# A change to a kernel

A Trainium2 kernel in raw Bass. Each change is traced through the code before it is run; then its result is given, and at the end why.

## The inputs

From the reference program:

~~~python
D_MODEL = 1024
BATCH = 1
SEQ = 256
DEPTH = 2
SSM_GROUP = 16
SSM_GROUPS = 32
SSM_WIDTH = SSM_GROUP * SSM_GROUPS
SSM_STATE = 64
N_HEADS = 8
HEAD_DIM = 64
V_DIM = 2 * HEAD_DIM
QK_WIDTH = N_HEADS * 2 * HEAD_DIM
ATTN_WIDTH = N_HEADS * V_DIM
Q_BLOCK = 128
ROPE_THETA = 10000.0
IN_COLS = SSM_WIDTH + 2 * QK_WIDTH + ATTN_WIDTH + 2 * D_MODEL
SPLITS = [SSM_WIDTH,
          SSM_WIDTH + QK_WIDTH,
          SSM_WIDTH + 2 * QK_WIDTH,
          SSM_WIDTH + 2 * QK_WIDTH + ATTN_WIDTH,
          SSM_WIDTH + 2 * QK_WIDTH + ATTN_WIDTH + D_MODEL]
D_FF = 2816
N_EXPERTS = 8
TOP_K = 2
N_DENSE = (DEPTH + 1) // 2
N_MOE = DEPTH // 2
EPS = 1e-6
SUBLN_EPS = 1e-5
kernel_name = 'hybrid_s5_diffattn_moe_trunk'
~~~

The reference program's inputs, by name, type and shape:

~~~text
x: float32 [1, 256, 1024]
positions: int32 [1, 256]
mix_norm: float32 [2, 1024]
w_in: float32 [2, 1024, 5632]
ssm_lambda_re: float32 [2, 32, 64]
ssm_lambda_im: float32 [2, 32, 64]
ssm_log_dt: float32 [2, 32]
ssm_b_re: float32 [2, 32, 64, 16]
ssm_b_im: float32 [2, 32, 64, 16]
ssm_c_re: float32 [2, 32, 16, 64]
ssm_c_im: float32 [2, 32, 16, 64]
ssm_d: float32 [2, 32, 16]
w_glu: float32 [2, 512, 512]
b_glu: float32 [2, 512]
lambda_q1: float32 [2, 64]
lambda_k1: float32 [2, 64]
lambda_q2: float32 [2, 64]
lambda_k2: float32 [2, 64]
subln: float32 [2, 128]
w_proj_ssm: float32 [2, 512, 1024]
w_proj_attn: float32 [2, 1024, 1024]
w_out: float32 [2, 1024, 1024]
ffn_norm: float32 [2, 1024]
dense_w_gate: float32 [1, 1024, 2816]
dense_w_up: float32 [1, 1024, 2816]
dense_w_down: float32 [1, 2816, 1024]
router_w: float32 [1, 1024, 8]
moe_w_gate: float32 [1, 8, 1024, 2816]
moe_w_up: float32 [1, 8, 1024, 2816]
moe_w_down: float32 [1, 8, 2816, 1024]
final_norm: float32 [1024]
~~~

## The kernel

This version passes the check below. Parts that the changes do not touch are left out, as marked.

~~~python
import math
from contextlib import ExitStack
import numpy as np
import concourse.bass as bass
from concourse import mybir
F32 = mybir.dt.float32
F32R = mybir.dt.float32r
BF16 = mybir.dt.bfloat16
I32 = mybir.dt.int32
U32 = mybir.dt.uint32
ALU = mybir.AluOpType
ACT = mybir.ActivationFunctionType
AX_X = mybir.AxisListType.X
P = 128
SEQ, D, DEPTH = 256, 1024, 2
NT = SEQ // P
# ... lines 17 to 26 left out
FF, EXPERTS = 2816, 8
FB = 256
NJ = FF // FB
# ... lines 30 to 33 left out
MAX_ROUNDS = EXPERTS + 3
# ... lines 35 to 39 left out
SEG = 33
# ... lines 41 to 69 left out
FFN_SLOTS = [("g", 0), ("u", 0)]
# ... lines 71 to 74 left out
NB = 6
ROUND_SLOTS = [(w, 0, h) for w in "gu" for h in range(2)]
# ... lines 77 to 81 left out
LAST_UP = [ROUND_AT["u" if j < NB - 1 else "gu", j, 1] for j in range(NB)]
# ... lines 83 to 128 left out
TR = []
for _l in range(DEPTH):
# ... lines 131 to 136 left out
                TR += [(_l, _w, 2 * _h), (_l, _w, 2 * _h + 1)]
    TR += [(_l, "h2", g) for g in range(4)]
    if _l == 0:
# ... lines 140 to 146 stand in the diff
    ctx = ExitStack()
    with ctx:
        here = [(nc.sbuf_base + 63) // 64 * 64]
        def at(name, shape, dt, addr):
            return nc.alloc_sbuf_tensor_at(name, list(shape), dt, offset=addr)
# ... lines 152 to 164 left out
        def sem(name):
            return ctx.enter_context(nc.semaphore(name))
# ... lines 167 to 219 left out
        a_u, a_yh, a_yl = room(4096), room(4096), room(4096)
# ... lines 221 to 229 left out
        xn = at("x_normed", [P, NT, D], F32, a_v)
# ... lines 231 to 267 left out
        aTl = at("actT_lo", [P, 2, 2, SEQ], F32R, a_yh)
# ... lines 269 to 273 left out
        bTl = at("eactT_lo", [P, 2, 4, P], F32R, a_hT + 4096)
        rawx = at("w_raw_more", [P, 1, SLOT], F32, a_tab + 8192)
        whx = [at("w_hi_more0", [P, 1, SLOT], F32R, a_rr), at("w_hi_more1", [P, 1, SLOT], F32R, a_tab + 16384)]
# ... lines 277 to 282 stand in the diff
        xnm = at("x_normed_mid", [P, NT, D], BF16, a_att + 2048)
        xnl = at("x_normed_lo", [P, NT, D], BF16, a_hT + 8192)
        ST = at("selectT", [P, SEQ], F32R, a_att + 1024)
        gfin = at("final_gain", [P, D], F32, a_u)
        outt = at("out_tok", [P, NT, D], F32, a_k)
        mp = [a_tab]
        def rt(name, shape, dt=F32):
            a = mp[0]
            mp[0] += size(shape, dt)
            return at(name, shape, dt, a)
        rw = rt("router_w", [P, KD, EXPERTS])
        rwh = rt("router_w_hi", [P, KD, EXPERTS], F32R)
        rwl = rt("router_w_lo", [P, KD, EXPERTS], F32R)
        lgT = rt("logits_by_expert", [P, SEQ])
# ... lines 297 to 299 left out
        topf = rt("top_at_f", [P, NT, 8])
        five = rt("per_expert", [P, 1 + 2 * NT, 8])
        iota8, placed, G = five[:, 0], five[:, 1:1 + NT], five[:, 1 + NT:]
# ... lines 303 to 306 left out
        g1 = rt("gate_first", [P, NT])
        g2 = rt("gate_second", [P, NT])
# ... lines 309 to 312 left out
        belowf = rt("below_f", [P, P])
        ones = rt("ones", [P, P])
        cnt = rt("expert_counts", [P, 8])
        over = rt("over", [P, 8])
        overc = rt("over_cum", [P, 8])
        ohr = rt("over_round", [P, 3, 8])
        prod = rt("over_prod", [P, 3, 1 + 2 * NT, 8])
        picked = rt("over_picked", [P, 3, 1 + 2 * NT])
        placeR = rt("round_place", [P, NT, 12])
        gateR = rt("round_gate", [P, NT, 12])
        eF = rt("round_expert_f", [P, 12])
        eI = rt("round_expert", [P, 12], I32)
        rF = rt("rounds_f", [P, 2])
# ... lines 326 to 331 stand in the diff
        def su(name, shape, dt=F32):
            a = sp_[0]
# ... lines 334 to 355 left out
        def bank(b):
            return PS[:, b, :]
        s_raw = [sem(f"raw_landed{p}") for p in range(NR)]
        s_hi, s_lo, s_used = sem("w_hi_ready"), sem("w_lo_ready"), sem("w_used")
        s_x0, s_cols, s_c, s_b = sem("x_landed"), sem("columns_landed"), sem("c_landed"), sem("b_landed")
        s_lam = sem("lambda_rows_landed")
        s_gf, s_rw, s_out = sem("final_gain_landed"), sem("router_landed"), sem("out_stored")
        s_pool, s_dve, s_actc = sem("pool_step"), sem("dve_step"), sem("act_step")
        s_const = sem("constants_ready")
        s_q1, s_lams, s_lame = sem("decay_angle_ready"), sem("lambda_sums_ready"), sem("lambda_exp_ready")
        s_ang, s_trig, s_dt = sem("angles_ready"), sem("trig_ready"), sem("dt_ready")
        s_bl, s_e, s_tmz, s_tm = sem("b_powers_ready"), sem("c_powers_ready"), sem("direct_zeroed"), sem("direct_landed")
        s_u4, s_zt = sem("u_lags_landed"), sem("z_landed")
        s_of, s_ss, s_rstd, s_xn = sem("out_times_gain"), sem("norm_sum"), sem("norm_rstd_ready"), sem("x_normed_ready")
        s_gr, s_xf, s_ft = sem("gain_row_landed"), sem("x_summed"), sem("dense_down_written")
        s_tr, s_thi = sem("tr_written"), sem("tr_hi_taken")
        s_trf = [sem("tr_free_even"), sem("tr_free_odd")]
        s_acc, s_accA, s_accV = sem("acc_written"), sem("acc_taken_act"), sem("acc_taken_dve")
        s_rope = sem("roped")
        s_bu, s_buf, s_rot = sem("bu_written"), sem("bu_taken"), sem("turned_back")
        s_yc, s_yv = sem("y_products"), sem("y_taken")
        s_gsq, s_gin, s_gth, s_yg, s_ygh, s_ygl = (sem("gelu_square"), sem("gelu_inner"), sem("gelu_tanh_ready"),
                                                   sem("gelu_ready"), sem("yS_hi_ready"), sem("yS_lo_ready"))
        s_sc, s_nb, s_ex, s_w = sem("scores_written"), sem("exp_bias_ready"), sem("exp_ready"), sem("attn_w_ready")
        s_osq, s_ors, s_on = sem("o_squared"), sem("o_rstd_ready"), sem("o_normed")
        s_m = sem("m_ready")
        s_alo = sem("actT_lo_ready")
        s_gu, s_sg, s_act = sem("gate_up_written"), sem("silu_ready"), sem("act_ready")
        s_lg, s_route = sem("exp_second_ready"), sem("routed")
        s_M = sem("choices_ready")
        s_rwh, s_rwl = sem("router_w_hi_ready"), sem("router_w_lo_ready")
# ... lines 387 to 392 stand in the diff
        s_one, s_grow = sem("one_row_ready"), sem("first_gain_spread")
        s_w4, s_turn = sem("block_turn_ready"), sem("turns_ready")
        R_TR = len(ROUND_TR)
        TR0 = len(TR)
        USED_MIX, USED_FFN = 15, 2 * NJ - 1
        GU0 = NJ
        USED0, USED_ROUND = 2 * USED_MIX + USED_FFN, SEG - NB
# ... lines 400 to 403 left out
        def used(seg, i, r=None):
            if seg in (0, 2):
# ... lines 406 to 410 left out
                mine = sum(1 for k in range(i + 1) if slot_block(k)[1] != slot_block(k)[2] - 1)
                return s_used, (0 if seg == 0 else USED_MIX + USED_FFN) + mine
            if seg == 1:
                kind, j = FFN_SLOTS[i]
# ... lines 415 to 421 left out
            mine = sum(1 for k in range(i + 1) if k not in LAST_UP)
# ... lines 423 to 435 left out
        def freed(n, r=None):
            if r is None:
                return s_trf[n % 2], n // 2 + 1
            return s_trf[n % 2], r * (R_TR // 2) + (n // 2 + 1)
# ... lines 440 to 459 left out
        def act_split(act, seg, i, r=None, ahead=False):
# ... lines 461 to 477 left out
            nc.scalar.activation(split_of(seg, i)[0], raw_of(seg, i), ACT.Copy).then_inc(s_hi, 1)
        def dve_split(dve, seg, i, r=None, ahead=False):
            dve.wait_ge(s_hi, nslot(seg, i + (SEG + 1 if ahead else 1), r))
            h, l_ = split_of(seg, i)
            nc.vector.tensor_tensor(l_, raw_of(seg, i), h.bitcast(F32), ALU.subtract).then_inc(s_lo, 1)
# ... lines 483 to 492 left out
        class Own:
            def __init__(self, eng, s):
                self.eng, self.s, self.n, self.r, self.per = eng, s, 0, None, 0
            def do(self, ins):
                ins.then_inc(self.s, 1)
                self.n += 1
            def settle(self):
                if self.r is None:
# ... lines 501 to 506 stand in the diff
            stream = t["stream"]
            def load(seg, i, src, r=None, ahead=False):
# ... lines 509 to 518 left out
            def load_gain(n):
                sp.dma_start(grow[:, :], t["gain_rows"][n:n + 1, :].to_broadcast([P, D])).then_inc(s_gr, 16)
# ... lines 521 to 539 left out
            def shift_direct(l):
                sp.wait_ge(s_tmz, l + 1)
                sp.wait_ge(*freed(TR_AT[l, "tT", 0]))
# ... lines 543 to 571 left out
            sp.wait_ge(s_route, 1)
            rounds = sp.value_load(rI[0:1, 0:1], min_val=EXPERTS, max_val=MAX_ROUNDS)
# ... lines 574 to 588 left out
        def start_turns(own, l, V=nc.vector):
# ... lines 590 to 597 left out
        def double_turns(own, n, V=nc.vector, scratch=None):
# ... lines 599 to 613 left out
        def _(pool):
# ... lines 615 to 664 left out
            own.do(nc.gpsimd.tensor_copy(iota8[:, :], iotai[:, 0:8]))
            own.do(nc.gpsimd.affine_select(out=belowf[:, :], in_=belowf[:, :], compare_op=ALU.is_gt, fill=0.0,
                                           base=0, pattern=[[1, P]], channel_multiplier=-1))
            own.settle()
# ... lines 669 to 674 stand in the diff
            own = Own(act, s_actc)
            act.dma_start(grow[0:1, :], t["gain_rows"][0:1, :]).then_inc(s_gr, 16)
            act.dma_start(cols[:, :], t["columns"]).then_inc(s_cols, 16)
            act.dma_start(rows_[:, :], t["rows"].to_broadcast([P, 4 * DEPTH * HD])).then_inc(s_lam, 16)
            def norm_sum(q, c, ready, dst):
                cs = slice(c * 512, (c + 1) * 512)
                act.wait_ge(*ready)
                nc.scalar.activation(dst[:, cs], x[:, q, cs], ACT.Square, scale=D ** -0.5,
# ... lines 683 to 689 left out
            def norm_hi(l, which, groups=range(4)):
                for g in groups:
# ... lines 692 to 694 left out
                    nc.scalar.activation(hTh[:, 4 * kh:4 * kh + 4, q * P:(q + 1) * P],
                                         bank(norm_bank(l, which, g)).rearrange("p (k n) -> p k n", n=P), ACT.Copy).then_inc(s_thi, 1)
# ... lines 697 to 715 left out
            for l in range(DEPTH):
# ... lines 717 to 725 left out
                for s in range(SEG):
                    if s == 2:
                        if l:
                            act.wait_ge(s_zt, 16 * 32)
                        for q in range(2):
                            act.wait_ge(s_acc, 2 * B0 + q + 1)
                            nc.scalar.activation(uS[:, :, 2 * q:2 * q + 2, :].rearrange("p i c k -> p i (c k)"),
                                                 bank(q).rearrange("p (n i) -> p i n", i=LAGS), ACT.Copy).then_inc(s_accA, 1)
# ... lines 734 to 740 left out
                    if s in (12, 14):
                        b = 5 + (s - 12) // 2
                        for q in range(NT):
                            act.wait_ge(s_acc, 2 * (B0 + b) + q + 1)
                            nc.scalar.activation(v[:, q, (b - 5) * 512:(b - 4) * 512],
                                                 bank(2 * PAIR_OF[b] + q), ACT.Copy).then_inc(s_accA, 1)
# ... lines 747 to 763 left out
                    if 0 <= s - 17 < HEADS:
                        act.wait_ge(*freed(TR_AT[l, "o", s - 17]))
# ... lines 766 to 783 left out
                    if s == Z_LANDED_AT:
                        act.wait_ge(s_zt, 16 * 32 * (l + 1))
                        nc.scalar.activation(by_block(ySh), by_lag(zT), ACT.Copy, scale=0.5).then_inc(s_ygh, 1)
                    if s in (6, 8, 10, 12):
                        b = (s - 4) // 2
                        dst = qT if b < 3 else kT
                        for q in range(NT):
# ... lines 791 to 793 left out
                            nc.scalar.activation(dst[:, h0:h0 + 4, q * P:(q + 1) * P],
                                                 bank(4 + n % 2).rearrange("p (h n) -> p h n", h=4), ACT.Copy).then_inc(s_trf[n % 2], 1)
                    if 0 <= s - 15 < HEADS:
# ... lines 797 to 800 left out
                        for q in range(NT):
                            n, off = (q + 1) * P, q * P
                            for c in range(2):
                                src = bank(2 + c)[:, (1 - q) * 256:(1 - q) * 256 + n]
                                i = nc.scalar.activation(prob[:, c, off:off + n], src, ACT.Exp, scale=SCALE,
                                                         bias=nb[:, 2 * q + c:2 * q + c + 1],
                                                         accum_out=sm[:, 2 * q + c:2 * q + c + 1])
                        i.then_inc(s_ex, 1)
                    if s == 22:
                        act.wait_ge(s_yg, l + 1)
                        nc.scalar.activation(by_block(ySh), by_lag(zT), ACT.Copy, scale=0.25).then_inc(s_ygh, 1)
                    if s in (28, 30):
                        for g in (s - 28, s - 27):
                            n = TR_AT[l, "mT", g]
                            act.wait_ge(s_tr, n + 1)
                            nc.scalar.activation(hTh[:, 2 * g:2 * g + 2, :],
                                                 bank(4 + n % 2).rearrange("p (k n) -> p k n", k=2), ACT.Copy,
# ... lines 818 to 825 left out
                if l == 1:
                    act.wait_ge(s_ss, 16)
                    act.dma_start(gfin[:, :], t["final_norm"].rearrange("(o d) -> o d", o=1).to_broadcast([P, D])).then_inc(s_gf, 16)
                if l == 0:
                    split_ahead(act_split, act, seg, SEG - 1)
                    for j in range(NJ):
# ... lines 832 to 835 left out
                        if j:
                            act.wait_ge(s_act, j)
# ... lines 838 to 841 left out
                        act.wait_ge(s_act, j + 1)
                        nc.scalar.activation(aTh[:, j % 2], act_t[:, :].rearrange("p (k n) -> p k n", k=2),
                                             ACT.Copy).then_inc(s_thi, 1)
# ... lines 845 to 850 left out
                    norm_sum(1, 1, (s_xf, 4), outsq[1])
                    norm_hi(1, 0, [1, 2, 3])
            act.wait_ge(s_rw, 16)
            nc.scalar.activation(rwh[:, :, :], rw[:, :, :], ACT.Copy).then_inc(s_rwh, 1)
            for i in range(RAHEAD):
                act_split(act, 3, i, PROLOGUE)
            def hs_hi(b, g):
                nc.scalar.activation(hsh[:, 4 * g:4 * g + 4, :], b.rearrange("p (k n) -> p k n", n=P), ACT.Copy).then_inc(s_hsh, 1)
# ... lines 859 to 861 left out
            for q in range(NT):
                nc.scalar.activation(xnh[:, q, :], xn[:, q, :], ACT.Copy).then_inc(s_xh, 1)
            for g in range(2):
                act.wait_ge(s_hsw, g + 1)
                hs_hi(bank(2 + g), g)
            act.wait_ge(s_route, 1)
            rounds = act.value_load(rI[0:1, 0:1], min_val=EXPERTS, max_val=MAX_ROUNDS)
            last_round = act.value_load(rI[0:1, 1:2], min_val=EXPERTS - 1, max_val=MAX_ROUNDS - 1)
            def act_round(r, first, last=False):
                def written(name):
                    n = TR0 + ROUND_TR.index(name)
                    act.wait_ge(s_tr, r * R_TR + (n + 1))
                    return bank(4 + n % 2)
                def act_hi(j):
                    b, n = written(f"act{j}"), block_width(j)
                    nc.scalar.activation(bTh[:, j % 2, 0:n // P, :], b[:, 0:n].rearrange("p (k n) -> p k n", n=P),
                                         ACT.Copy).then_inc(s_thi, 1)
                for i in range(SEG):
                    if i in (29, 31):
                        act_hi(4 + (i - 29) // 2)
                    if i in (30, 31) and not last:
# ... lines 883 to 886 left out
                    if first and i in MID_AT:
                        q = MID_AT.index(i)
                        act.wait_ge(s_xr, q + 1)
                        nc.scalar.activation(xnm[:, q, :], xn[:, q, :], ACT.Copy).then_inc(s_xm, 1)
                    if i in (7, 13, 19, 25):
                        act_hi((i - 7) // 6)
                    if i in LAST_UP:
                        j = LAST_UP.index(i)
                        n = block_width(j)
                        act.wait_ge(s_gu, r * NB + (GU0 + j + 1))
                        act.wait_ge(s_act, r * NB + (GU0 + j))
                        nc.scalar.activation(moe_sg[:, 0:n], bank(2 + 4 * (j % 2))[:, 0:n], ACT.Silu).then_inc(s_sg, 1)
                for c in range(2):
                    if c == 0:
# ... lines 901 to 907 stand in the diff
            act_round(last_round, False, last=True)
            for k, (q, c, _) in enumerate(SCATTERS):
                norm_sum(q, c, (s_xf, 4 + k + 1), outsq[2 * q])
            act.wait_ge(s_rstd, NT * 4 + 2)
            act.wait_ge(s_of, 2)
            nc.scalar.activation(outt[:, 1, :], outt[:, 1, :], ACT.Copy, scale=rstd[:, 1:2]).then_inc(s_fin, 1)
# ... lines 914 to 916 left out
        def _(dve):
# ... lines 918 to 926 left out
            def row_scale(n, q):
                dve.wait_ge(s_rstd, NT * n + q + 1)
                own.settle()
                for c in range(2):
                    cs = slice(c * 512, (c + 1) * 512)
                    V.tensor_scalar(xn[:, q, cs], xn[:, q, cs], rstd[:, q:q + 1], None, ALU.mult).then_inc(s_xn, 1)
# ... lines 933 to 1031 left out
            def b_powers(l, part):
# ... lines 1033 to 1039 left out
                if part == 0:
# ... lines 1041 to 1043 left out
                    V.tensor_tensor(Bl[l][:, 0], x1, x2, ALU.subtract).then_inc(s_bl, 1)
# ... lines 1045 to 1085 left out
            def norm_lo(l, which, g):
                n = TR_AT[l, ("h1", "h2")[which], g]
                q, kh = g // 2, g % 2
                dve.wait_ge(s_thi, thi[0] + ((0, 2, 1, 3).index(g) if (l, which) == (0, 0) else g) + 1)
                at_ = (slice(None), slice(4 * kh, 4 * kh + 4), slice(q * P, (q + 1) * P))
                V.tensor_tensor(hTl[at_], bank(norm_bank(l, which, g)).rearrange("p (k n) -> p k n", n=P), hTh[at_].bitcast(F32),
                                ALU.subtract).then_inc(s_trf[n % 2], 1)
# ... lines 1093 to 1144 left out
            def out_block(l, b, tiles=range(NT)):
                pair, cs = PAIR_OF[b], slice(block_column(b), block_column(b) + 512)
                for q in tiles:
                    dve.wait_ge(s_acc, acc_count(l, b, q))
                    src = bank(2 * pair + q)
                    if b < WO0:
                        g_ = gs if b < PA0 else ga
# ... lines 1152 to 1168 left out
            for l in range(DEPTH):
# ... lines 1170 to 1178 left out
                for s in range(SEG):
# ... lines 1180 to 1238 left out
                    if s == Z_LANDED_AT:
                        dve.wait_ge(s_ygh, 2 * l + 1)
                        V.scalar_tensor_tensor(by_block(ySl), by_lag(zT), 0.5, by_block(ySh).bitcast(F32),
                                               ALU.mult, ALU.subtract).then_inc(s_ygl, 1)
# ... lines 1243 to 1258 left out
                    if s == 23:
                        dve.wait_ge(s_ygh, 2 * (l + 1))
                        V.scalar_tensor_tensor(by_block(ySl), by_lag(zT), 0.25, by_block(ySh).bitcast(F32), ALU.mult,
                                               ALU.subtract).then_inc(s_ygl, 1)
# ... lines 1263 to 1297 left out
                if l == 0:
                    split_ahead(dve_split, dve, seg, SEG - 1)
                    for j in range(NJ):
# ... lines 1301 to 1307 left out
                        V.tensor_tensor(act_t[:, :], sg[:, :], bank(gate_bank(j) + 1), ALU.mult).then_inc(s_act, 1)
# ... lines 1309 to 1320 left out
                        V.tensor_tensor(aTl[:, j % 2].rearrange("p k n -> p (k n)"), act_t[:, :],
                                        aTh[:, j % 2].rearrange("p k n -> p (k n)").bitcast(F32),
                                        ALU.subtract).then_inc(s_alo, 1)
                    split_ahead(dve_split, dve, 1, SEG - 2)
                    def dense_sum(q, c):
# ... lines 1326 to 1328 left out
                        i.then_inc(s_xf, 1)
# ... lines 1330 to 1342 left out
            V.tensor_tensor(rwl[:, :, :], rw[:, :, :], rwh[:, :, :].bitcast(F32), ALU.subtract).then_inc(s_rwl, 1)
            dve_split(dve, 3, 0, PROLOGUE)
            def select(first=False):
                own.settle()
                if first:
                    for q in range(NT):
                        V.tensor_scalar(S0[:, q, :], iota128[:, :], pcol[:, q:q + 1], None, ALU.is_equal).then_inc(s_S0, 1)
# ... lines 1350 to 1357 left out
            V.tensor_copy(lgT[0:EXPERTS, :], bank(4 + n % 2)[0:EXPERTS, 0:SEQ]).then_inc(s_trf[n % 2], 1)
# ... lines 1359 to 1361 left out
            dve.wait_ge(*freed(n))
# ... lines 1363 to 1369 left out
            V.tensor_tensor(ex2[:, :], top[:, :, 1], top[:, :, 0], ALU.subtract).then_inc(s_lg, 1)
# ... lines 1371 to 1395 left out
            dve.wait_ge(*freed(n))
# ... lines 1397 to 1431 left out
            V.tensor_copy(rI[:, :], rF[:, :]).then_inc(s_route, 1)
            dve.wait_ge(s_route, 1)
            rounds = dve.value_load(rI[0:1, 0:1], min_val=EXPERTS, max_val=MAX_ROUNDS)
            last_round = dve.value_load(rI[0:1, 1:2], min_val=EXPERTS - 1, max_val=MAX_ROUNDS - 1)
            def hs_lo(g):
                V.tensor_tensor(hsl[:, 4 * g:4 * g + 4, :].rearrange("p k n -> p (k n)"), bank(2 + g),
                                hsh[:, 4 * g:4 * g + 4, :].rearrange("p k n -> p (k n)").bitcast(F32),
                                ALU.subtract).then_inc(s_hsf, 1)
            for g in range(2):
                dve.wait_ge(s_hsh, g + 1)
# ... lines 1442 to 1458 stand in the diff
                own.r = r
                his = [0]
                def hi_taken(name):
                    his[0] += 1
                    assert [w for w in ROUND_TR if w[:2] != "ST"][his[0] - 1] == name
                    dve.wait_ge(s_thi, r * NB + (THI0 + his[0]))
                    return TR0 + ROUND_TR.index(name)
                def act_lo(j):
                    t, n = hi_taken(f"act{j}"), block_width(j)
                    V.tensor_tensor(bTl[:, j % 2, 0:n // P].rearrange("p k n -> p (k n)"), bank(4 + t % 2)[:, 0:n],
# ... lines 1469 to 1478 stand in the diff
                        act_lo(4 + (i - 29) // 2)
                    if i in (30, 31) and not last:
                        dve.wait_ge(s_hsh, r * 2 + (2 + i - 29))
                        hs_lo(i - 30)
                    if not last or i + RAHEAD < SEG:
                        round_split(dve_split, dve, i, r)
                    if first and i in REST_AT:
                        q = REST_AT.index(i)
                        dve.wait_ge(s_hsw, 2)
                        dve.wait_ge(s_xh, q + 1)
                        V.tensor_tensor(xn[:, q, :], xn[:, q, :], xnh[:, q, :], ALU.subtract).then_inc(s_xr, 1)
                    if first and i in LO_AT:
# ... lines 1491 to 1498 stand in the diff
                    if i == SEG // 2 and not last:
                        own.do(V.tensor_copy(pcol[:, :], placeR[:, :, bass.ds(r + 1, 1)].rearrange("p t o -> p (t o)")))
                        select()
                    if i in LAST_UP[:5] or i == 28:
                        j = LAST_UP.index(i) if i in LAST_UP else 5
                        n = block_width(j)
                        dve.wait_ge(s_sg, r * NB + (GU0 + j + 1))
                        if j == 5:
# ... lines 1507 to 1513 stand in the diff
            dve_round(0, True)
            assert own.n - base == own.per
            own.n = base
            with dve.Fori(1, rounds - 1) as r:
                dve_round(r, False)
            assert own.n - base == own.per
# ... lines 1520 to 1526 stand in the diff
                cs = slice(c * 512, (c + 1) * 512)
                V.tensor_tensor(outt[:, 1, cs], x[:, 1, cs], gfin[:, cs], ALU.mult).then_inc(s_of, 1)
# ... lines 1529 to 1533 left out
        def _(pe):
# ... lines 1535 to 1538 left out
                return mm(out, lh, rl, start=False, stop=stop)
            def tr_bank(n):
                if n >= 2:
# ... lines 1542 to 1548 stand in the diff
                for k, s in enumerate(srcs):
                    i = nc.tensor.transpose(dst[:, k * P:(k + 1) * P], s, ident[:, :])
                i.then_inc(s_tr, 1)
            def idle_products(n, b=7):
                for _ in range(n):
                    mm(bank(b)[:, 0:P], identb[:, :], maskb[:, :], start=True, stop=True)
            def to_T(l, name, n, groups=range(4)):
                for g in groups:
# ... lines 1557 to 1559 left out
                    transposes(b, [xn[:, q, k * P:(k + 1) * P] for k in range(4 * kh, 4 * kh + 4)])
# ... lines 1561 to 1581 left out
            def between(l, todo):
                for what, h in todo:
                    if what == "scores":
                        if h == 0:
                            acc_free(l, 5)
                            pe.wait_ge(*freed(TR_AT[l, "qkT", 9]))
# ... lines 1588 to 1604 left out
                    elif what == "o":
                        b = tr_bank(TR_AT[l, "o", h])
                        pe.wait_ge(*freed(TR_AT[l, "wT", h]))
# ... lines 1608 to 1625 left out
                    elif what == "bu":
                        if h == 0:
                            pe.wait_ge(s_u4, 16 * 32 * (l + 1))
                            pe.wait_ge(*freed(TR_AT[l, "bT", 2]))
                            pe.wait_ge(*freed(TR_AT[l, "bT", 3]))
# ... lines 1631 to 1672 left out
            for l in range(DEPTH):
# ... lines 1674 to 1682 left out
                for s in range(SEG - 2):
# ... lines 1684 to 1693 left out
                    if blk == U_BLOCK:
                        pe.wait_ge(*freed(TR_AT[l, "h1", 2 + h]))
# ... lines 1696 to 1699 left out
                    if blk == PA0:
                        pe.wait_ge(*freed(TR_AT[l, "oT", 3 + 4 * h]))
                    if blk == WO0:
                        pe.wait_ge(*freed(TR_AT[l, "mT", 1]))
# ... lines 1704 to 1741 left out
                pe.wait_ge(*freed(TR_AT[l, "mT", 3]))
# ... lines 1743 to 1758 left out
                if l:
                    pe.wait_ge(*freed(TR_AT[l, "h2", 3]))
                if l == 0:
                    def gate_up2(j):
                        for n, what in enumerate("gu"):
                            i_ = FFN_AT[what, j]
                            if j:
                                pe.wait_ge(s_act, j)
                            pe.wait_ge(s_lo, nslot(1, i_) + 1)
                            H, L = parts(1, i_, KD)
                            for c in range(2):
                                cs = slice(c * P, (c + 1) * P)
                                for k in range(KD):
                                    if (j, n, c, k % 4) == (0, 0, 0, 0):
                                        pe.wait_ge(*freed(TR_AT[0, "h2", 2 + k // 4]))
# ... lines 1774 to 1806 left out
            pe.wait_ge(*freed(TR_AT[1, "logitsT", 0]))
# ... lines 1808 to 1828 left out
            idle_products(12)
            pe.wait_ge(s_S0, NT)
            for g in range(2):
                for kk in range(4):
                    k = 4 * g + kk
                    for q in range(NT):
                        i = mm(bank(2 + g)[:, kk * P:(kk + 1) * P], xn[:, q, k * P:(k + 1) * P], S0[:, q, :],
                               start=(kk == 0 and q == 0), stop=(kk == 3 and q == 1))
                i.then_inc(s_hsw, 1)
            idle_products(20)
# ... lines 1839 to 1857 stand in the diff
                def up(i):
                    kind, j, h = ROUND_SLOTS[i]
                    n = 512
                    if kind[0] == "g" and h == 0:
# ... lines 1862 to 1868 stand in the diff
                        pe.wait_ge(s_hsf, r * 2 + 2)
                    pe.wait_ge(s_lo, nslot(3, i, r) + 1)
                    nk = SLOT // n
                    H, L = parts(3, i, nk)
                    for k in range(nk):
                        m = mm3(bank(2 + 4 * (j % 2) + (kind == "u"))[:, 0:n], hsh[:, nk * h + k, :], hsl[:, nk * h + k, :],
                                H[:, k, :], L[:, k, :], start=(h == 0 and k == 0), stop=(nk * h + k == KD - 1))
                    m.then_inc(s_gu if i in LAST_UP else s_used, 1)
                def turn(j):
                    b = tr_bank_r(r, f"act{j}")
                    pe.wait_ge(s_act, r * NB + (GU0 + j + 1))
                    transposes(b, [moe_act[:, k * P:(k + 1) * P] for k in range(block_width(j) // P)])
                def down(i):
# ... lines 1882 to 1888 stand in the diff
                    for c in range(2):
                        for k in range(2):
# ... lines 1891 to 1893 left out
                                    stop=(d == NJ - 1 and k == 1))
                        if (d, c) == (NJ - 1, 0):
# ... lines 1896 to 1903 stand in the diff
                    if i in (7, 13, 19, 25):
                        turn((i - 7) // 6)
                    if i == 29:
                        turn(4)
                    if i == 30 and not last:
# ... lines 1909 to 1911 left out
                    if i == 31:
                        turn(5)
                        if not last:
# ... lines 1915 to 1917 left out
                    else:
                        up(i)
# ... lines 1920 to 1926 stand in the diff
    return (10000.0 ** (-np.arange(0, HD, 2, dtype=np.float32) / HD)).astype(np.float32).reshape(1, -1)
SSM_ORDER = np.arange(SSM_W).reshape(CT, 4, 2, GCH).transpose(0, 2, 1, 3).reshape(-1)
# ... lines 1929 to 1946 left out
def ffn_slot(gate, up, down, what):
    kind, j = what
# ... lines 1949 to 1951 left out
def round_slot(gate, up, down, what):
    kind, j, h = what
    if kind == "d":
        return slot_of(down, 2 * j, 2, 0, D)
    if kind == "gu":
        last = np.concatenate([w[:, 512 * j:512 * j + block_width(j)] for w in (gate, up)], 1)
# ... lines 1958 to 1996 left out
~~~

## The check

Each version is built for the chip and then run in the instruction-level simulator with its race detector on. The run must end, and the outputs must be finite and agree with the reference within bounds. A version can fail by a data race, a semaphore race, a deadlock, NaN or inf, wrong values, a read of memory that it has not written, or a refusal by the build. The simulator fills memory that was never written with NaN and refuses most reads of bytes that still belong to an earlier tile. The race detector takes semaphore waits and drains, with what follows from them, as order. Queue order serves between TensorE's matmuls and transposes, except in the row-tile case below; on another engine it does not order a compute instruction's write after an earlier compute instruction's read, whatever the distance. It also counts as data races, when nothing orders them, two engines on one PSUM bank and 32-partition quadrant, reads included; two matmuls from different row tiles of one tiling mode into one bank and quadrant; and two Pool instructions in which different Q7 cores both read or both write the same 16 partitions, the cores being counted from each operand's start partition. A wait on an engine's compute instruction covers its earlier compute instructions. Most reads of SBUF or PSUM bytes last written under another tensor's name are refused, padding included.

## Change 1, to the kernel above

~~~diff
--- before.py
+++ after.py
@@ -140,7 +140,8 @@
         TR += [(1, _w, _h) for _j in FFN_SETUP for _part in FFN_SETUP[_j] for _w, _h in _part]
     TR += [] if _l == 0 else [(1, "logitsT", 0), (1, "logits", 0), (1, "places", 0)]
 TR_AT = {what: n for n, what in enumerate(TR)}
-ROUND_TR = ["ST0", "ST1"] + [f"act{j}" for j in range(NB)]
+ROUND_TR = [f"act{j}" for j in range(NB)]
+LAST_TR = ROUND_TR + ["ST0", "ST1"]
 def block_width(j):
     return 512 if j < NB - 1 else FF - 512 * (NB - 1)
 def trunk(nc, t):
@@ -277,6 +278,7 @@
         wlx = [at("w_lo_more0", [P, 1, SLOT], F32R, a_rr + 8192), at("w_lo_more1", [P, 1, SLOT], F32R, a_tab + 24576)]
         ysh = at("y_slots_hi", [P, D], F32R, a_yh)
         ysl = at("y_slots_lo", [P, D], F32R, a_yl)
+        yrow = at("y_slots", [P, D], F32, a_yh)
         S0 = at("select_first", [P, NT, P], F32, a_att)
         S = at("select", [P, NT, P], BF16, a_hT + 12288)
         xnh = at("x_normed_hi", [P, NT, D], BF16, a_q + 4096)
@@ -326,6 +328,16 @@
         rI = rt("rounds", [P, 2], I32)
         iota128 = rt("iota128", [P, P])
         iotai = rt("iota_int", [P, P], I32)
+        beyond = rt("beyond_first", [P, NT, 8])
+        later = rt("later_round", [P, 8])
+        at_round = rt("choice_round", [P, NT, 8])
+        at_row = rt("choice_row", [P, NT, 8])
+        mine = rt("choice_here", [P, NT, 2, NT, 8])
+        in_last = rt("choice_in_last", [P, NT, NT])
+        rowf = rt("row_f", [P, NT, NT])
+        rowd = rt("row_distance", [P, NT])
+        rowi = rt("row_number", [P, NT, NT], U32)
+        wgt = rt("row_weight", [P, NT, NT])
         pcol = rt("place_now", [P, NT])
         gcol = rt("gate_now", [P, NT])
         sp_ = [a_k]
@@ -387,6 +399,7 @@
         s_S, s_ysh, s_ysl, s_scat, s_scatv = sem("select_ready"), sem("y_hi_ready"), sem("y_lo_ready"), sem("scattered"), sem("scatter_taken")
         s_fin = sem("out_ready")
         s_y0 = sem("y_first_half_written")
+        s_yw, s_g, s_gadd, s_idx = sem("y_rows_stored"), sem("rows_fetched"), sem("rows_added"), sem("row_numbers_ready")
         s_xh, s_xl = sem("x_normed_hi_ready"), sem("x_normed_pieces_ready")
         s_xr, s_xm = sem("x_normed_rest_ready"), sem("x_normed_mid_ready")
         s_S0, s_hsw, s_hsh, s_hsf = sem("first_select_ready"), sem("rows_gathered"), sem("rows_hi_taken"), sem("rows_taken")
@@ -501,6 +514,7 @@
                     self.eng.wait_ge(self.s, self.n)
                 else:
                     self.eng.wait_ge(self.s, self.r * self.per + self.n)
+        y_rows = nc.dram_tensor("y_rows", (MAX_ROUNDS, P, D), F32, kind="Internal").ap()
         block = ctx.enter_context(nc.Block())
         @block.sync
         def _(sp):
@@ -669,6 +683,61 @@
             own.do(nc.gpsimd.tensor_copy(onesb[:, :], ones[:, :]))
             own.settle()
             nc.gpsimd.tensor_copy(below[:, :], belowf[:, :]).then_inc(s_const, 1)
+            pool.wait_ge(s_route, 1)
+            G_ = nc.gpsimd
+            over_q = lambda a: a.rearrange("p (o e) -> p o e", o=1).to_broadcast([P, NT, 8])
+            own.do(G_.tensor_scalar(beyond[:, :, :], placed[:, :, :], float(P), None, ALU.is_gt))
+            own.do(G_.tensor_tensor(later[:, :], overc[:, :], iota8[:, :], ALU.subtract))
+            own.settle()
+            own.do(G_.tensor_scalar(later[:, :], later[:, :], float(EXPERTS - 1), None, ALU.add))
+            own.settle()
+            own.do(G_.tensor_tensor(at_round[:, :, :], beyond[:, :, :], over_q(later[:, :]), ALU.mult))
+            own.do(G_.tensor_scalar(at_row[:, :, :], beyond[:, :, :], -float(P), -1.0, ALU.mult, ALU.add))
+            own.settle()
+            own.do(G_.tensor_tensor(at_round[:, :, :], at_round[:, :, :], over_q(iota8[:, :]), ALU.add))
+            own.do(G_.tensor_tensor(at_row[:, :, :], at_row[:, :, :], placed[:, :, :], ALU.add))
+            own.settle()
+            own.do(G_.tensor_scalar(beyond[:, :, :], at_round[:, :, :], float(P), None, ALU.mult))
+            own.settle()
+            own.do(G_.tensor_tensor(at_row[:, :, :], at_row[:, :, :], beyond[:, :, :], ALU.add))
+            for c in range(2):
+                own.do(G_.tensor_tensor(mine[:, c, 0], over_q(iota8[:, :]), topf[:, :, c:c + 1].to_broadcast([P, NT, 8]), ALU.subtract))
+            own.settle()
+            for c in range(2):
+                own.do(G_.tensor_scalar(mine[:, c, 0], mine[:, c, 0], 0.0, None, ALU.is_equal))
+            own.settle()
+            for c in range(2):
+                own.do(G_.tensor_tensor(mine[:, c, 1], mine[:, c, 0], at_row[:, :, :], ALU.mult))
+            own.settle()
+            for c in range(2):
+                own.do(G_.tensor_tensor(mine[:, c, 0], mine[:, c, 0], at_round[:, :, :], ALU.mult))
+            own.settle()
+            for n in (4, 2, 1):
+                for c in range(2):
+                    own.do(G_.tensor_tensor(mine[:, c, :, :, 0:n], mine[:, c, :, :, 0:n], mine[:, c, :, :, n:2 * n], ALU.add))
+                own.settle()
+            for c, g_ in enumerate((g1, g2)):
+                own.do(G_.tensor_scalar(in_last[:, c, :], mine[:, c, 0, :, 0], rF[:, 1:2], None, ALU.is_equal))
+                own.do(G_.tensor_tensor(rowd[:, :] if c == 0 else rowf[:, 1, :], mine[:, 1 - c, 1, :, 0], mine[:, c, 1, :, 0], ALU.subtract))
+            own.settle()
+            for c, g_ in enumerate((g1, g2)):
+                own.do(G_.tensor_tensor(rowf[:, c, :], rowd[:, :] if c == 0 else rowf[:, 1, :], in_last[:, c, :], ALU.mult))
+                own.do(G_.tensor_tensor(wgt[:, c, :], g_[:, :], in_last[:, c, :], ALU.mult))
+            own.settle()
+            for c, g_ in enumerate((g1, g2)):
+                own.do(G_.tensor_tensor(rowf[:, c, :], rowf[:, c, :], mine[:, c, 1, :, 0], ALU.add))
+                own.do(G_.tensor_tensor(wgt[:, c, :], g_[:, :], wgt[:, c, :], ALU.subtract))
+            own.settle()
+            last_round = pool.value_load(rI[0:1, 1:2], min_val=EXPERTS - 1, max_val=MAX_ROUNDS - 1)
+            pool.wait_ge(s_yw, last_round * 16)
+            G_.tensor_copy(rowi[:, :, :], rowf[:, :, :]).then_inc(s_idx, 1)
+            pool.wait_ge(s_idx, 1)
+            for c in range(2):
+                for q in range(NT):
+                    if c:
+                        pool.wait_ge(s_gadd, q + 1)
+                    G_.indirect_dma_start(xn[:, q, :], None, y_rows.rearrange("r p d -> (r p) d"),
+                                          bass.IndirectOffsetOnAxis(ap=rowi[:, c, q:q + 1], axis=0)).then_inc(s_g, 16)
             norm_power(4)
         @block.scalar
         def _(act):
@@ -901,7 +970,12 @@
                         act.wait_ge(s_y0, r + 1)
                     else:
                         act.wait_ge(s_used, r * USED_ROUND + (USED0 + USED_ROUND))
-                    nc.scalar.activation(ysh[:, c * 512:(c + 1) * 512], bank(c), ACT.Copy).then_inc(s_ysh, 1)
+                    if c == 0 and not first:
+                        act.wait_ge(s_yw, r * 16)
+                    nc.scalar.activation((ysh if last else yrow)[:, c * 512:(c + 1) * 512], bank(c), ACT.Copy).then_inc(s_ysh, 1)
+                if not last:
+                    act.wait_ge(s_ysh, r * 2 + 4)
+                    act.dma_start(y_rows[bass.ds(r, 1), :, :].rearrange("o p d -> (o p) d"), yrow[:, :]).then_inc(s_yw, 16)
             act_round(0, True)
             with act.Fori(1, rounds - 1) as r:
                 act_round(r, False)
@@ -1442,17 +1516,22 @@
                 hs_lo(g)
             for i in range(1, RAHEAD):
                 dve_split(dve, 3, i, PROLOGUE)
-            own.do(V.memset(gcol[:, :], 0.0))
-            own.do(V.memset(ST[:, :].bitcast(F32), 0.0))
-            own.settle()
-            V.memset(ysh[:, :].bitcast(F32), 0.0).then_inc(s_ysh, 2)
-            V.memset(ysl[:, :].bitcast(F32), 0.0).then_inc(s_ysl, 2)
-            def scattered(r, last=False):
+            V.memset(gcol[:, :], 0.0).then_inc(s_ysh, 2)
+            dve.wait_ge(s_ysh, 2)
+            def scattered():
+                dve.wait_ge(s_gadd, 4)
                 for k, (q, c, b) in enumerate(SCATTERS):
-                    dve.wait_ge(s_scat, r * 4 + (k + 1))
+                    dve.wait_ge(s_scat, k + 1)
                     V.scalar_tensor_tensor(x[:, q, c * 512:(c + 1) * 512], bank(b), gcol[:, q:q + 1],
-                                           x[:, q, c * 512:(c + 1) * 512], ALU.mult, ALU.add).then_inc(s_xf if last else s_scatv, 1)
-            own.per = 3
+                                           x[:, q, c * 512:(c + 1) * 512], ALU.mult, ALU.add).then_inc(s_xf, 1)
+            def add_rows(c):
+                dve.wait_ge(s_idx, 1)
+                for q in range(NT):
+                    dve.wait_ge(s_g, 16 * (2 * c + q + 1))
+                    if c:
+                        dve.wait_ge(s_gadd, q + 1)
+                    V.scalar_tensor_tensor(x[:, q, :], xn[:, q, :], wgt[:, c, q:q + 1], x[:, q, :], ALU.mult, ALU.add).then_inc(s_gadd, 1)
+            own.per = 2
             base = own.n
             THI0 = thi[0]
             def dve_round(r, first, last=False):
@@ -1469,10 +1548,11 @@
                                     bTh[:, j % 2, 0:n // P].rearrange("p k n -> p (k n)").bitcast(F32),
                                     ALU.subtract).then_inc(s_trf[t % 2], 1)
                 for i in range(SEG):
-                    if i == 3:
-                        scattered(r)
+                    if last and i in (10, 20):
+                        add_rows(i // 10 - 1)
+                    if last and i == SEG - 1:
                         for q in range(NT):
-                            n = TR0 + ROUND_TR.index(f"ST{q}")
+                            n = TR0 + LAST_TR.index(f"ST{q}")
                             dve.wait_ge(s_tr, r * R_TR + (n + 1))
                             V.tensor_copy(ST[:, q * P:(q + 1) * P], bank(4 + n % 2)[:, 0:P]).then_inc(s_trf[n % 2], 1)
                     if i in (29, 31):
@@ -1491,8 +1571,7 @@
                         q = LO_AT.index(i)
                         dve.wait_ge(s_xm, q + 1)
                         V.tensor_tensor(xnl[:, q, :], xn[:, q, :], xnm[:, q, :], ALU.subtract).then_inc(s_xl, 1)
-                    if i == 4:
-                        dve.wait_ge(s_scatv, r * 4 + 4)
+                    if last and i == 4:
                         own.do(V.tensor_copy(gcol[:, :], gateR[:, :, bass.ds(r, 1)].rearrange("p t o -> p (t o)")))
                     if i in (7, 13, 19, 25):
                         act_lo((i - 7) // 6)
@@ -1507,7 +1586,7 @@
                             dve.wait_ge(s_tr, r * R_TR + (TR0 + ROUND_TR.index("act4") + 1))
                         ups = bank(3 + 4 * (j % 2)) if j < NB - 1 else bank(2 + 4 * (j % 2))[:, n:2 * n]
                         V.tensor_tensor(moe_act[:, 0:n], moe_sg[:, 0:n], ups[:, 0:n], ALU.mult).then_inc(s_act, 1)
-                for c in range(2):
+                for c in range(2 if last else 0):
                     dve.wait_ge(s_ysh, r * 2 + (2 + c + 1))
                     V.tensor_tensor(ysl[:, c * 512:(c + 1) * 512], bank(c), ysh[:, c * 512:(c + 1) * 512].bitcast(F32),
                                     ALU.subtract).then_inc(s_ysl, 1)
@@ -1520,7 +1599,7 @@
             own.n = base
             dve_round(last_round, False, last=True)
             own.settle()
-            scattered(rounds, last=True)
+            scattered()
             dve.wait_ge(s_gf, 16)
             dve.wait_ge(s_xf, 4 + 4)
             for c in range(2):
@@ -1542,7 +1621,7 @@
                     pe.wait_ge(*freed(n - 2))
                 return bank(4 + n % 2)
             def tr_bank_r(r, name):
-                n = TR0 + ROUND_TR.index(name)
+                n = TR0 + LAST_TR.index(name)
                 pe.wait_ge(*freed(n - 2, r))
                 return bank(4 + n % 2)
             def transposes(dst, srcs):
@@ -1839,19 +1918,20 @@
             pe.wait_ge(s_route, 1)
             rounds = pe.value_load(rI[0:1, 0:1], min_val=EXPERTS, max_val=MAX_ROUNDS)
             last_round = pe.value_load(rI[0:1, 1:2], min_val=EXPERTS - 1, max_val=MAX_ROUNDS - 1)
-            def scatter(r, last=False):
+            def scatter():
+                pe.wait_ge(*freed(TR0 + LAST_TR.index("ST1"), last_round))
+                pe.wait_ge(*freed(TR0 + LAST_TR.index("ST0"), last_round))
                 for c in range(2):
                     cs = slice(c * 512, (c + 1) * 512)
                     two = [(slice(q * P, (q + 1) * P), bank(b)) for q, c_, b in SCATTERS if c_ == c]
-                    pe.wait_ge(s_ysh, r * 2 + (c + 1))
+                    pe.wait_ge(s_ysh, last_round * 2 + (2 + c + 1))
                     if c:
-                        if last:
-                            idle_products(10, b=4)
-                        pe.wait_ge(s_ysl, r * 2 + 2)
+                        idle_products(10, b=2)
+                        pe.wait_ge(s_ysl, 2)
                     for tk, b in two:
                         mm(b, ST[:, tk], ysh[:, cs], start=True, stop=False)
                     if c == 0:
-                        pe.wait_ge(s_ysl, r * 2 + 1)
+                        pe.wait_ge(s_ysl, 1)
                     for tk, b in two:
                         mm(b, ST[:, tk], ysl[:, cs], start=False, stop=True).then_inc(s_scat, 1)
             def pe_round(r, last=False):
@@ -1862,7 +1942,7 @@
                         if j == 0:
                             pe.wait_ge(s_hsf, r * 2 + 1)
                         elif j == 1:
-                            pe.wait_ge(s_scatv, r * 4 + 2)
+                            pe.wait_ge(s_act, r * NB + GU0)
                         else:
                             pe.wait_ge(s_act, r * NB + (GU0 + j - 1))
                     if (kind, j, h) == ("g", 0, 1):
@@ -1882,7 +1962,7 @@
                     d = ROUND_SLOTS[i][1]
                     j = d // 2
                     if d == 0:
-                        pe.wait_ge(s_scatv, r * 4 + 4)
+                        pe.wait_ge(s_ysh, r * 2 + 2)
                     pe.wait_ge(s_lo, nslot(3, i, r) + 1)
                     pe.wait_ge(*freed(TR0 + ROUND_TR.index(f"act{j}"), r))
                     H, L = parts(3, i, 2)
@@ -1896,8 +1976,7 @@
                             m.then_inc(s_y0, 1)
                     m.then_inc(s_used, 1)
                 for i in range(SEG):
-                    if i == 3:
-                        scatter(r)
+                    if last and i == SEG - 1:
                         for q in range(NT):
                             b = tr_bank_r(r, f"ST{q}")
                             mm(b[:, 0:P], S[:, q, :], identb[:, :], start=True, stop=True).then_inc(s_tr, 1)
@@ -1920,7 +1999,7 @@
             with pe.Fori(0, rounds - 1) as r:
                 pe_round(r)
             pe_round(last_round, last=True)
-            scatter(rounds, last=True)
+            scatter()
 def by_chunk(a, n):
     return a.reshape(DEPTH, n, P).transpose(2, 0, 1)
 def inv_freq():
~~~

### Trace

1. Hunks in order.
 - `ROUND_TR` loses ST0/ST1, so R_TR goes from 8 to 6. `LAST_TR` appends them at 6 and 7.
 - `yrow` is added at `a_yh`, beside `ysh`.
 - Ten small `rt` tensors go before `pcol`.
 - Semaphores `s_yw, s_g, s_gadd, s_idx` are added, and DRAM `y_rows` (11,128,1024).
 - Pool computes row numbers and weights, then issues four indirect fetches into `xn`.
 - ACT stores each round's y from `yrow`; only the last round fills `ysh`.
 - DVE drops the memsets of ST, ysh and ysl and gets `add_rows`; `scattered` runs once and `own.per` is 2.
 - ST copies, the `gcol` copy and ysl happen only in the last round.
 - PE: `scatter` runs once, the `s_scatv` waits are replaced, and the ST products run at i = 32.

2. Space at `a_tab`. The new tensors take 64+32+64+64+256+16+16+8+16+16 = 552 bytes, before any rounding. The visible ones are mostly 32 to 512 bytes, with `lgT` at 1024. The next named tenant is `rawx` at `a_tab + 8192`. The growth is small; not all sizes are printed.

3. Pool arithmetic. Is the row right? For a choice with `placed` = 130, `beyond` = 1 and row = 130-128-1 = 1. `later` = overc - e + 7, so the round is overc + 7, which is 8 for the first overflow. Without overflow the round is e and the row is placed-1. `mine` masks by `topf`, and n = 4, 2, 1 sums eight columns. A choice in the last round takes the other choice's row and weight g - g = 0. Both choices cannot be in one round, because a round has one expert. Every fetched row therefore lies in rounds 0 to last_round-1, which ACT has stored. The code filling `overc` and `placed` is left out.

4. Pool hazards. Does any write follow an unsettled read? `beyond` is read by two instructions, settled, then rewritten. `mine[:, c, 0]` is read for `mine[:, c, 1]`, settled, then rewritten. `rowf[:, 1]` and `wgt` are updated in place after a settle. All operands are in SBUF and start at partition 0. `pool.wait_ge(s_route, 1)` covers the earlier DVE writes of `rF`, `overc`, `g1` and `g2`. Each dependent group has its `own.settle()`.

5. Transposes. With R_TR = 6 each parity frees 3 banks a round, matching `r * (R_TR // 2)`. In the last round ST0 at TR0+6 waits `freed(n - 2, r)`, act4's release, and ST1 waits act5's. The ST copies increment `s_trf`, and `scatter` waits for both. The counts agree.

6. Removed `s_scatv` waits. At j = 1, banks 6 and 7 were last used by j = 5 of the former round. `pe.wait_ge(s_act, r * NB + GU0)` counts every activation product before round r. At d = 0, banks 0 and 1 need ACT to have taken y: `s_ysh` is 2 from the `gcol` memset and gains 2 a round, so r*2+2 means round r-1 is taken. For r = 0 the memset supplies it. These close.

7. `yrow` and `ysh` share bytes. Round r > 0 writes only after `act.wait_ge(s_yw, r * 16)`, meaning r stores have landed. The store itself waits `s_ysh` at r*2+4. In the last round `ysh` is written by ACT under its own name before PE and DVE read it. Only one store at a time counts on `s_yw`, since the next is issued after that wait. No mixture arises there.

8. `own.per`. Per ordinary round the `gcol` copy is gone, leaving the `pcol` copy and whatever `select` counts: 3-1 = 2. The last round's `gcol` copy is base+1, and settle waits last_round*2+base+1. ysl is incremented twice in all, and `scatter` waits for 1 and 2. Consistent.

9. Are `xn` bytes free for the fetch? `xn` is read in round 0 to make the pieces. Pool waits `s_yw` at last_round*16. ACT's stores come after its Silu waits on later DVE products, so those reads are behind it. The second fetch of tile q waits `s_gadd` at q+1, so it does not overwrite an unread tile. The buffer reuse is ordered, provided the counts on `s_gadd` are themselves reached for the right reason.

10. Are the counts on `s_g` unambiguous? For c = 0 the loop issues q = 0 and q = 1 with no wait between them:
 `G_.indirect_dma_start(xn[:, q, :], ... ).then_inc(s_g, 16)`.
Both are in flight on one semaphore. DVE then does `dve.wait_ge(s_g, 16 * (2 * c + q + 1))`, so its first wait is for 16, and reads `xn[:, 0, :]`. The two transfers contribute 32 in total. The value 16 can come from tile 1's transfer, or from some engine increments of each, while tile 0 has not landed.

11. Could the Pool queue make the first transfer finish first? The Trainium skill's DMA page says the engines finish independently, that a single queue does not order completion, and that two DMAs in flight on one semaphore let a wait for the first pass early. It asks for one semaphore per in-flight slot. No wait on Pool between the two issues supplies an order, and `s_idx` precedes both.

12. The second pair. Fetch c = 1, q = 0 starts after `s_gadd` ≥ 1, which needs only `s_g` ≥ 16. Tile 1 of c = 0 may still be in flight, so waits for 32 and 48 can also be met by mixed increments. Only the wait for 64 counts everything. `s_raw` in the kernel is one semaphore per buffer (`raw_landed{p}`); `s_g` has no such split.

13. Remaining places. `scatter` waits for the releases of banks 4 and 5; the `SCATTERS` bank numbers are left out. `idle_products(10, b=2)` uses a bank last read for j = 4, whose product came before act5 on DVE, and PE waited for act5 in `turn(5)`. `scattered` waits `s_gadd` ≥ 4 before updating `x`. Progress is not circular: Pool needs the stores of earlier rounds, and DVE's adds need Pool.

14. Weighing. Row arithmetic, bank releases and the store chain hold on the printed lines. The first fault met is the wait on `s_g` for 16 with two fetches counted on it. The code has the race on every run, though values may come out right when the transfers land in order. A detector would name it a semaphore race before the dependent stale read of `xn` shows. A pass would require shared-queue completion to be counted as order. The forecast is a semaphore race.

Verdict before the run: it fails with a semaphore race (chance of passing: 14 in 100).

### Result

The version failed with a semaphore race.

~~~text
SemaphoreRace: DVE (I-4986) waits for semaphore $183 rows_fetched >= 16, which can be met by Pool (I-1541) (incremented it to 16) and also by Pool (I-1544) (incremented it to 32): on hardware the wait may pass after either.
~~~

## Trying a fix

Steps 10 to 12 found this: DVE's wait for `rows_fetched` >= 16 can be met by I-1541 or I-1544, the fetches of tiles 0 and 1. The later waits at 32 and 48 share the slip. Each tile needs its own semaphore, because a tile's second fetch already follows its first add.

~~~diff
--- before.py
+++ after.py
@@ -400,5 +400,6 @@
         s_fin = sem("out_ready")
         s_y0 = sem("y_first_half_written")
-        s_yw, s_g, s_gadd, s_idx = sem("y_rows_stored"), sem("rows_fetched"), sem("rows_added"), sem("row_numbers_ready")
+        s_yw, s_gadd, s_idx = sem("y_rows_stored"), sem("rows_added"), sem("row_numbers_ready")
+        s_g = [sem(f"rows_fetched{q}") for q in range(NT)]
         s_xh, s_xl = sem("x_normed_hi_ready"), sem("x_normed_pieces_ready")
         s_xr, s_xm = sem("x_normed_rest_ready"), sem("x_normed_mid_ready")
@@ -738,5 +739,5 @@
                         pool.wait_ge(s_gadd, q + 1)
                     G_.indirect_dma_start(xn[:, q, :], None, y_rows.rearrange("r p d -> (r p) d"),
-                                          bass.IndirectOffsetOnAxis(ap=rowi[:, c, q:q + 1], axis=0)).then_inc(s_g, 16)
+                                          bass.IndirectOffsetOnAxis(ap=rowi[:, c, q:q + 1], axis=0)).then_inc(s_g[q], 16)
             norm_power(4)
         @block.scalar
@@ -1528,5 +1529,5 @@
                 dve.wait_ge(s_idx, 1)
                 for q in range(NT):
-                    dve.wait_ge(s_g, 16 * (2 * c + q + 1))
+                    dve.wait_ge(s_g[q], 16 * (c + 1))
                     if c:
                         dve.wait_ge(s_gadd, q + 1)
~~~

Each `s_g[q]` now has one fetch in flight. The wait for 16 counts only the first fetch of that tile; the second is issued after `s_gadd` reaches q + 1, hence after that wait, and brings the count to 32. One semaphore is added and no SBUF bytes. The remaining risk is a fault that the first one hid, in the final scatter's banks or in memory shared by left-out tensors, but the printed waits there agree. Chance of passing: 82 in 100.

The patched version passed the check.

The pass confirms that one semaphore per tile removes the ambiguous wait; it does not prove every row number or weight, and the patched version was not run on a chip. The patch cures the fault. It adds no order between the two tiles, so both fetches of a pair may still be in flight, and it costs one semaphore.

## Why change 1 failed

The deciding rule is on the Trainium skill's DMA page: the engines of a transfer finish independently, so with two transfers in flight on one semaphore a wait meant for the first can be met by increments of the second. Nothing protected these lines before the change, because the fetches did not exist; the scatter ran on TensorE every round. On a chip, by that page, the wait can pass while tile 0 has not landed, and the product would read stale `xn` bytes.

The trace in hindsight. Step 10 decided it; step 11 showed that the Pool queue supplies no order between the two fetches. One false detail, in step 6: "banks 6 and 7 were last used by j = 5 of the former round". For j = 5 gate and up share `bank(2 + 4 * (j % 2))` = bank 6, with n = 256; bank 7's last activation-product read there is j = 3. The count `r * NB + GU0` covers both, so the conclusion stands. Step 12's further ambiguity is the same fault, absent from the patched version. Steps 3, 9 and 13 leaned on left-out lines (`overc`; `REST_AT`, `MID_AT` and `LO_AT`; `SCATTERS`). The failing run does not settle the row arithmetic; the patched version's pass shows only that its outputs agreed with the reference within bounds on the check's inputs.

To carry over. When a change issues several DMAs on one semaphore and waits for a partial multiple, check every DMA on that semaphore that the wait does not count. Its increments are safe when they are ordered after the wait, or after the increments that the wait counts; when they are ordered after neither, they can meet the wait.
